# A change to a kernel

A Trainium2 kernel in raw Bass. Each change is traced through the code before it is run; then its result is given, and at the end why.

## The inputs

From the reference program:

~~~python
D_MODEL = 1024
BATCH = 1
SEQ = 512
DEPTH = 2
CHUNK = 64
N_META = 16
PAD_FRONT = 128 - N_META
Q_BLOCK = 128
NORM_EPS = 1e-6
NEG_INF = -1e30
A_HEADS = 8
A_DIM = 64
IDX_HEADS = 8
IDX_DIM = 64
IDX_SCALE = (IDX_DIM ** -0.5) * (IDX_HEADS ** -0.5)
TOPK_MAX = 256
B_HEADS = 4
B_DK = 64
B_DV = 128
GLA_GATE_RANK = 16
GLA_TAU = 16.0
C_HEADS = 4
C_DK = 64
C_DV = 128
ROPE_BASE = 10000.0
D_HEADS = 8
D_DIM = 64
REL_BUCKETS = 32
REL_MAX_DIST = 128
SPLIT_AB = (A_HEADS * A_DIM, A_HEADS * A_DIM, A_HEADS * A_DIM, A_HEADS * A_DIM,
            IDX_HEADS * IDX_DIM, IDX_DIM, IDX_HEADS,
            B_HEADS * B_DK, B_HEADS * B_DK, B_HEADS * B_DV, B_HEADS * B_DV, GLA_GATE_RANK)
SPLIT_CD = (C_HEADS * C_DK, C_HEADS * C_DK, C_HEADS * C_DV, C_HEADS * C_DV,
            D_HEADS * D_DIM, D_HEADS * D_DIM, D_HEADS * D_DIM, D_HEADS * D_DIM)
W_AB = sum(SPLIT_AB)
W_CD = sum(SPLIT_CD)
MIX_AB = A_HEADS * A_DIM + B_HEADS * B_DV
N_EVEN = (DEPTH + 1) // 2
def setup_inputs(seed=0):
    out = dict(first_inputs(seed))
    for name, value in second_inputs(seed + 1).items():
        if name != "x":
            out[name + "_2"] = value
    return out
def setup_inputs(seed=0):
    import zlib
    import numpy as np
    out = dict(_drawn_inputs(seed))
    spreads = {}
    factors = {'rel_bias': 6.849,
     'a_q_a_norm_2': 8.0,
     'a_kv_a_norm_2': 6.006,
     'a_q_head_norm_2': 8.0,
     'a_k_head_norm_2': 8.0,
     'ffn2_norm_2': 8.0,
     'a_pool_scale_2': 7.666}
    for name, (base, spread) in spreads.items():
        noise = np.random.default_rng([zlib.crc32(name.encode()), seed]).standard_normal(out[name].shape)
        drawn = base * np.exp(spread * noise) if base else spread * noise
        out[name] = __import__('jax').numpy.asarray(drawn.astype(out[name].dtype))
    for name, factor in factors.items():
        out[name] = (out[name] * factor).astype(out[name].dtype)
    return out
~~~

## The kernel

This version passes the check below. Parts that the changes do not touch are left out, as marked.

~~~python
import numpy as np
import concourse.bass as bass
from concourse import mybir
from contextlib import ExitStack
F32 = mybir.dt.float32
F32R = mybir.dt.float32r
BF16 = mybir.dt.bfloat16
ALU = mybir.AluOpType
ACT = mybir.ActivationFunctionType
AX = mybir.AxisListType
P = 128
D = 1024
KT = D // P
SEQ = 512
# ... lines 15 to 21 left out
BC = 256
# ... lines 23 to 38 left out
QT, QN = KT // 2, SEQ // 2
LEFT = ("A11", "S1", "S2", "S4", "S3", "A12", "A22")
RIGHT = ("B11", "T1", "T2", "B22", "T3", "B21", "T4")
ACCUMULATOR = (0, 1, 0, 1, 0, 2, 0)
T_ORDER = ("T1", "T4", "T2", "T3")
# ... lines 44 to 112 left out
class Block:
    def __init__(self, weight, rows, cols, evac, form="F", bank=None):
        self.weight, self.rows, self.cols, self.evac, self.form, self.bank = weight, rows, cols, evac, form, bank
        self.kts = rows[1] // P
def weight_plan():
    blocks, first = [], {}
    def add(name, weight, layer, row0, nrows, col0, ncols, evac, form="F", bank=None):
        first[name] = len(blocks)
        for c in range(col0, col0 + ncols, BC):
            w = min(BC, col0 + ncols - c)
            n = (NT + (form == "T1")) if form[0] == "T" else -(-w // P) * (1 + (form == "H"))
            j = n * ((c - col0) // BC)
            blocks.append(Block((weight, layer), (row0, nrows), [(c, w, 0)], evac * n, form, bank[j:j + n] if bank else None))
# ... lines 126 to 184 left out
    for b in blocks:
        b.unit0 = unit
        for i, e in enumerate(b.evac):
# ... lines 188 to 191 left out
            bank = b.bank[i] if b.bank else (unit + 2) % 4
            taken = (bank, bank + 1) if b.form == "W" else (0, 1, 2) if b.form == "S" else (bank,)
            slots.append((e, a if e == "A" else d, bank, sorted({held[x] for x in taken if x in held}) if b.form != "S" or i == 0 else []))
# ... lines 195 to 201 left out
def evacs_before(b, engine):
    return sum(x[0] == engine for x in UNITS[:units_before(b)])
# ... lines 204 to 206 left out
for _b, _blk in enumerate(BLOCKS):
# ... lines 208 to 213 left out
def program(nc, inp, const_in, buckets_in, out, bias_line):
    ctx = ExitStack()
    sems = {}
    def S(name):
        if name not in sems:
            sems[name] = ctx.enter_context(nc.semaphore(name))
        return sems[name]
    ps = ctx.enter_context(nc.psum_tensor("ps", [P, 8, 512], F32))
    def at(name, off, shape, dtype=F32):
        assert off % 8 == 0
        return nc.alloc_sbuf_tensor_at(name, shape, dtype, offset=SBUF0 + 4 * off)
    H = at("H", 0, [P, KT, T])
    raw = at("raw", 4224, [P, 2, KT, BC])
    wh = at("wh", 8320, [P, 2, KT, BC], F32R)
    wl = at("wl", 12416, [P, 2, KT, BC], F32R)
    XA, XB = 16512, 20736
# ... lines 230 to 235 left out
    def const(name, c0=0, n=None, rows=P):
# ... lines 237 to 279 left out
    weighed = at("weighed", XA, [P, 512])
    factors = at("factors", XA + 512, [P, 512])
# ... lines 282 to 285 left out
    pt = at("pt", XB, [P, 4, 5 * P])
    bm_first = at("bm_first", 44184, [P, 2, META + 2 * P])
    NH1 = at("NH1", XA, [P, KT, T], F32R)
    NL1 = at("NL1", XB, [P, KT, T], F32R)
# ... lines 290 to 297 left out
    att1 = at("att1", 38880, [P, 2, 2, P])
    ob1 = at("ob1", 39392, [P, 2, 512])
    stat1 = at("stat1", 40416, [P, 2, 6, LH])
    dgT = at("dgT", 28352, [P, 4, SEQ])
    weight = at("weight", 30400, [P, 2, 1792])
    soft = at("soft", 33984, [P, 2, 1152])
    soft_lo = at("soft_lo", 33984, [P, 2, 1152], F32R)
    soft_hi = at("soft_hi", 36288, [P, 2, 1024], F32R)
    suffix_r = at("suffix_r", 51584, [P, P], F32R)
    minus_r = at("minus_r", 51712, [P, P], F32R)
    later = at("later", 38336, [P, 2, 1152])
    dqT = at("dqT", 40640, [P, 4, SEQ])
    dkT = at("dkT", 42688, [P, 4, T])
    MHs = at("MHs", 40640, [P, 4, SEQ], F32R)
    MLs = at("MLs", 42688, [P, 4, T], F32R)
    dv = at("dv", 44800, [P, NT + 1, 512])
    MHr = at("MHr", 47360, [P, 4, SEQ], F32R)
    MLr = at("MLr", 49408, [P, 4, SEQ], F32R)
    K[3] = at("K3", 47360, [P, CONST_DATA[3].shape[1]])
# ... lines 317 to 324 stand in the diff
    head_gain = at("head_gain", 29552, [P, 2, MQK])
    GH = at("GH", GA + 40, [P, KT, SEQ], F32R)
    GL = at("GL", GB - 88, [P, KT, SEQ], F32R)
    both = at("both", 29744, [P, SEQ])
    lath = at("lath", 29744, [P, 5, SEQ], F32R)
    latl = at("latl", 32304, [P, 5, SEQ], F32R)
    ut = at("ut", 34864, [P, 4, SEQ])
    qlat = at("qlat", 36912, [P, 3, SEQ])
    kvlat = at("kvlat", 38448, [P, 2, SEQ])
    kr = at("kr", 39472, [ROPE, SEQ])
    kvtok = at("kvtok", 39984, [P, NT, 1024])
    krt = at("krt", 44080, [P, NT, ROPE])
    qtab = at("qtab", 44208, [P, 4, NT, ROPE // 2])
    ktab = at("ktab", 44464, [P, 4, NT, ROPE // 2])
    rl = at("rl", 44720, [P, 2 * NT])
    kss = at("kss", 44728, [P, NT])
    gain_at_row = at("gain_at_row", 44736, [MQK, 2])
    lat_squares = at("lat_squares", 51032, [P, 2, SEQ])
    qtT = at("qtT", XA, [P, HEADS, SEQ])
    qtok = at("qtok", XB, [P, NT, HEADS * MQK])
    sq = at("sq", 23808, [P, HEADS * MQK])
    qroot = at("qroot", 24832, [P, NT, HEADS])
    kroot = at("kroot", 24864, [P, NT, HEADS])
    mmx = at("mmx", 24896, [P, 2 + 2 * HEADS, 1])
    ropet = at("ropet", 28016, [P, 4, HEADS, ROPE // 2])
    ktT = at("ktT", 29744, [P, HEADS, SEQ])
    mlg = at("mlg", 33840, [P, 2, SEQ])
    mpt = at("mpt", 34864, [P, 4, SEQ])
    ksq = at("ksq", 34864, [P, NT, HEADS * HD])
    ktok = at("ktok", 36912, [P, 2, HEADS * MQK])
    mweighed = at("mweighed", 38448, [P, 512])
# ... lines 356 to 368 stand in the diff
    rsq = at("rsq", 32824, [P, SEQ])
    xo = at("xo", 29744, [P, NT, D])
    xcols = slice(META, T)
    order = ["ab", "cd", "ffn0", "mla", "qlat", "kvlat", "ffn1", "ffn2", "conv", "ffn3"]
    LATE = ["ab", "cd", "ffn0", "mla", "ffn1", "ffn2", "conv", "ffn3"]
    LATE_GAIN = {"ab": ROW_AT["norm_g"], "cd": ROW_AT["norm_g"] + 8, "ffn0": NROWS, "mla": ROW_AT["mix_norm_2"], "ffn1": ROW_AT["ffn2_norm_2"],
                 "ffn2": ROW_AT["ffn1_norm_2"] + 8, "conv": ROW_AT["mix_norm_2"] + 8, "ffn3": ROW_AT["ffn2_norm_2"] + 8}
    mixh = lambda m: MH[:, m, :]
    mixl = lambda m: ML[:, m, :]
    mixparts = {"gla": lambda m: (MH[:, m:m + 4, :], ML[:, m:m + 4, :]), "dsa": lambda m: (MH[:, m:m + 4, :], ML[:, m:m + 4, :]),
                "ret": lambda m: (MHr, MLr),
                "mla": lambda m: (GH[:, m:m + 4, :], GL[:, m:m + 4, :])}
    tiles_before, roots_before = {}, {}
    tiles = roots = 0
    for i_, name in enumerate(order):
        tiles_before[name], roots_before[name] = (i_, tiles), roots
        tiles += {"qlat": 3, "kvlat": 2}.get(name, KT)
        roots += 2 if name == "ffn0" else 1
# ... lines 387 to 392 left out
    for i_, blk in enumerate(BLOCKS):
# ... lines 394 to 396 left out
    def load_block(sp, b):
        blk = BLOCKS[b]
        if b >= 2:
            sp.wait_ge(S("weights_low"), LOW_BEFORE[b - 1])
        w = inp[blk.weight[0]][blk.weight[1]]
        r0, nr = blk.rows
        for c0, n, to in blk.cols:
            src = w[r0:r0 + nr, c0:c0 + n].rearrange("(k p) c -> p k c", p=P)
            sp.dma_start(raw[:, b % 2, 0:blk.kts, to:to + n], src).then_inc(S(f"raw_ready_{b % 2}"), 16)
    def blk_cols(b):
        blk = BLOCKS[b]
        c0, n, to = blk.cols[-1]
        return to + n
    def seven_raw(b, name):
        row, col = int(name[1]) - 1, int(name[2]) - 1
        return raw[:, b % 2, QT * col:QT * col + QT, P * row:P * row + P]
    def seven_full(b, name):
        return seven_raw(b, name) if name[0] == "A" else ssum[:, int(name[1]) - 1, :, :]
    def seven_left(b, name, tile, extra):
        if name[0] == "A":
# ... lines 417 to 427 stand in the diff
        nc.gpsimd.tensor_tensor(ssum[:, 0, :, :], seven_raw(b, "A21"), seven_raw(b, "A22"), ALU.add).then_inc(S("gate_sum"), 1)
    def seven_sums_dve(dve, b):
        n = SEVENS.index(b)
        dve.wait_ge(S("gate_sum"), 2 * n + 1)
        nc.vector.tensor_tensor(ssum[:, 1, :, :], seven_raw(b, "A22"), ssum[:, 2, :, :], ALU.subtract).then_inc(S("gate_mix"), 1)
        dve.wait_ge(S("gate_mix"), 2 * n + 1)
        nc.vector.tensor_tensor(ssum[:, 3, :, :], seven_raw(b, "A12"), ssum[:, 1, :, :], ALU.subtract).then_inc(S("gate_mix"), 1)
    def seven_high(act, b):
        n = SEVENS.index(b)
        act.wait_ge(S(f"raw_ready_{b % 2}"), RAWC[b])
        act.wait_ge(S("unit_done"), units_before(b - 1))
        for name in LEFT:
            if name == "S1":
                act.wait_ge(S("gate_sum"), 2 * n + 2)
            elif name == "S2":
                act.wait_ge(S("gate_mix"), 2 * n + 1)
            elif name == "S4":
                act.wait_ge(S("gate_mix"), 2 * n + 2)
            nc.scalar.activation(seven_left(b, name, wh, swh), seven_full(b, name), ACT.Copy).then_inc(S("weights_high"), 1)
    def seven_low(pool, b):
        for j, name in enumerate(LEFT):
            pool.wait_ge(S("weights_high"), HIGH_BEFORE[b] + j + 1)
            nc.gpsimd.tensor_tensor(seven_left(b, name, wl, swl), seven_full(b, name), seven_left(b, name, wh, swh).bitcast(F32),
                                    ALU.subtract).then_inc(S("weights_low"), 1)
    def seven_pe(pe, b, f, first):
        u, n = BLOCKS[b].unit0, SEVENS.index(b)
        for j, (left, right) in enumerate(zip(LEFT, RIGHT)):
            pe.wait_ge(S("weights_low"), LOW_BEFORE[b] + j + 1)
            if left == "A11":
                wait_slot(pe, u)
            elif left in ("S2", "S4", "S3"):
                pe.wait_ge(S("gate_copy"), 3 * n + ("S2", "S4", "S3").index(left) + 1)
            elif left == "A22":
# ... lines 461 to 472 stand in the diff
                last.then_inc(S("gate_product"), 1)
    def seven_copy(act, b):
# ... lines 475 to 496 stand in the diff
            nc.scalar.activation(bf[:, m, :], H[:, m, META:T], ACT.Copy, scale=gain[:, g0 + m:g0 + m + 1]).then_inc(S("formed_base"), 1)
    def formed_sums_dve(dve, f, names):
        b = lambda row, col: bf[:, QT * row - QT:QT * row, QN * col - QN:QN * col]
        t = lambda name: tsum[:, T_ORDER.index(name), :, :]
        sums = {"T1": (b(1, 2), b(1, 1), 1), "T3": (b(2, 2), b(1, 2), 1), "T2": (b(2, 2), t("T1"), 1), "T4": (b(2, 1), t("T2"), 3)}
        dve.wait_ge(S("formed_base"), KT * f + KT)
        for name in names:
            p0, p1, after = sums[name]
            if name in ("T2", "T4"):
                dve.wait_ge(S("formed_sum"), 4 * f + after)
            nc.vector.tensor_tensor(t(name), p0, p1, ALU.subtract).then_inc(S("formed_sum"), 1)
    def formed_high_act(act, f):
        act.wait_ge(S("formed_sum"), 4 * f + 4)
        for j in range(4):
            nc.scalar.activation(thi[:, j, :, :], tsum[:, j, :, :], ACT.Copy).then_inc(S("formed_high"), 1)
    def formed_low_dve(dve, f, parts):
        for j in parts:
            dve.wait_ge(S("formed_high"), 4 * f + j + 1)
            nc.vector.tensor_tensor(tlo[:, j, :, :], tsum[:, j, :, :], thi[:, j, :, :].bitcast(F32), ALU.subtract).then_inc(S("formed_low"), 1)
    def split_high(act, b):
# ... lines 517 to 525 left out
        nc.scalar.activation(wh[:, b % 2, 0:k, 0:w], raw[:, b % 2, 0:k, 0:w], ACT.Copy).then_inc(S("weights_high"), 1)
    def split_first_high(act, h):
        ks = slice(4 * h, 4 * h + 4)
        act.wait_ge(S("raw_ready_0" if h else "raw_first"), 16)
        nc.scalar.activation(wh[:, 0, ks, :], raw[:, 0, ks, :], ACT.Copy).then_inc(S("weights_high" if h else "first_high"), 1)
    def split_low(pool, b):
# ... lines 532 to 538 left out
        for k0 in range(0, k, 2):
            if b == 0 and k0 % 4 == 0:
                pool.wait_ge(S("weights_high" if k0 else "first_high"), 1)
            ks = slice(k0, min(k, k0 + 2))
            nc.gpsimd.tensor_tensor(wl[:, b % 2, ks, 0:w], raw[:, b % 2, ks, 0:w], wh[:, b % 2, ks, 0:w].bitcast(F32), ALU.subtract).then_inc(S("weights_low"), 1)
    def wait_slot(pe, u):
        for v in UNITS[u][3]:
            e, n = UNITS[v][0:2]
            pe.wait_ge(S("evac_act" if e == "A" else "evac_dve"), n)
    def gemm_k(pe, b, i, k, hi, lo):
        blk = BLOCKS[b]
        s, total = b % 2, blk_cols(b)
        bank = bank_of(blk.unit0 + i)
        for n, (w, x) in enumerate(((wh, hi), (wh, lo), (wl, hi))):
            start, stop = k == 0 and n == 0, k == blk.kts - 1 and n == 2
            if blk.form == "W":
                m0, m1 = i * P, min(total, i * P + P)
                for h in range(2):
                    last = nc.tensor.matmul(ps[0:m1 - m0, bank + h, 0:T // 2], w[:, s, k, m0:m1],
                                            x(k)[:, h * (T // 2):(h + 1) * (T // 2)], start=start, stop=stop)
            elif blk.form == "H":
                m0, c0 = i // 2 * P, i % 2 * (T // 2)
                last = nc.tensor.matmul(ps[:, bank, 0:T // 2], w[:, s, k, m0:m0 + P], x(k)[:, c0:c0 + T // 2], start=start, stop=stop)
            elif blk.form == "F":
                m0, m1 = i * P, min(total, i * P + P)
                last = nc.tensor.matmul(ps[0:m1 - m0, bank, 0:SEQ], w[:, s, k, m0:m1], x(k), start=start, stop=stop)
            else:
                c0, n_tok = token_tile(i) if blk.form == "T1" else (i * P, P)
                last = nc.tensor.matmul(ps[0:n_tok, bank, 0:total], x(k)[:, c0:c0 + n_tok], w[:, s, k, 0:total], start=start, stop=stop)
        if k == blk.kts - 1:
            last.then_inc(S("unit_done"), 1)
    def gemm_halves(pe, b, hi, lo, ready):
# ... lines 571 to 576 left out
        for h in range(2):
            ready(pe, h)
            for i in range(2):
                bank = bank_of(blk.unit0 + i)
                o = ps[:, bank + h, 0:w] if wide else ps[:, bank, h * w:(h + 1) * w]
                for k in range(blk.kts):
                    for n, (weights, x) in enumerate(((wh, hi), (wh, lo), (wl, hi))):
# ... lines 584 to 608 left out
    H_READY = {"cd": evacs_before(FIRST["out_dsa"], "D"), "ffn0": evacs_before(FIRST["out_sb"], "D"),
               "mla": evacs_before(FIRST["mla_in"], "D") - KT, "ffn1": evacs_before(FIRST["mla_out"], "D"),
               "ffn2": evacs_before(FIRST["ffn2"], "D") - KT, "conv": evacs_before(FIRST["conv_in"], "D") - KT,
               "ffn3": evacs_before(FIRST["conv_out"], "D")}
    def late_src(name, m):
        return H[:, m, :] if name in ("ab", "cd") else H[:, m, META:T]
    def late_pair(name, m):
        return (NH1[:, m, :], NL1[:, m, :]) if name in ("ab", "cd") else (NH2[:, m, :], NL2[:, m, :])
    def late_square_at(name, m):
        return tmp[:, m % 2, 0:T] if name in ("ab", "cd") else ps[:, 6 + m % 2, :]
    def late_high(act, name, m):
# ... lines 620 to 624 left out
        else:
            act.wait_ge(S("evac_dve"), H_READY[name] + m + 1)
        nc.scalar.activation(late_pair(name, m)[0], late_src(name, m), ACT.Copy, scale=g).then_inc(S("norm_high"), 1)
# ... lines 628 to 708 left out
        step(dve, nc.vector.scalar_tensor_tensor(out=H[:, m, META:T], in0=H[:, m, META:T], scalar=gain[:, ROW_AT["final_g"] + m:ROW_AT["final_g"] + m + 1],
                                                 in1=rstd[:, 0:SEQ], op0=ALU.mult, op1=ALU.mult))
# ... lines 711 to 719 left out
    def lat_act(act, m):
        n = tiles_before["qlat"][1] + m
        act.wait_ge(S("evac_dve"), UNITS[BLOCKS[FIRST["mla_in"]].unit0 + LAT_UNIT[m]][1])
        nc.scalar.activation(lath[:, m, :], lat_src(m), ACT.Copy, scale=lat_gain(m)).then_inc(S("norm_high"), 1)
# ... lines 724 to 760 left out
    def step(eng, ins):
        key = "dve_step" if eng is dve_e[0] else "act_step" if eng is act_e[0] else "pool_step"
        chain[key] = chain.get(key, 0) + 1
        ins.then_inc(S(key), 1)
        eng.wait_ge(S(key), chain[key])
# ... lines 766 to 772 left out
        c0, n = token_tile(tile)
# ... lines 774 to 785 left out
        c0, n = token_tile(tile)
# ... lines 787 to 791 left out
    def gate_act(act, tag, i, tile0, tile, off=0):
        c0, n = token_tile(tile)
# ... lines 794 to 796 left out
        nc.scalar.activation(mixparts[tag](tile0)[0][:, :, c0:c0 + n], t4, ACT.Copy).then_inc(S(tag + "_mix_high"), 1)
# ... lines 798 to 833 left out
    def soft_pe(pe, A, ready):
# ... lines 835 to 869 left out
        def values(i):
# ... lines 871 to 880 left out
            for x, kt in enumerate(kts):
# ... lines 882 to 994 left out
    def soft_act(act, A, ready):
# ... lines 996 to 1009 left out
        def turned(i):
# ... lines 1011 to 1015 left out
            nc.scalar.activation(A.probs(i)[:, 0:t * P], ps[:, A.turn_at[i % len(A.turn_at)], 0:t * P], ACT.Copy).then_inc(S(tg + "_turned_out"), 1)
# ... lines 1017 to 1032 left out
    def ffn_act(act, f):
# ... lines 1034 to 1037 left out
        for b0, t0, pairs in ffn_blocks(f):
            if BLOCKS[b0].form == "S":
                seven_copy(act, b0)
            for p_ in range(pairs):
# ... lines 1042 to 1044 left out
                for i in range(2):
                    act.wait_ge(S("evac_dve"), UNITS[u + i][1])
                    nc.scalar.activation(sg[:, i, :], sg[:, i, :], ACT.Silu).then_inc(S("gate_silu"), 1)
                if BLOCKS[b0 + 2 * p_].form != "S" and t0 + p_:
                    split_high(act, b0 + 2 * p_ + 2)
                for i in range(2):
# ... lines 1051 to 1053 left out
                    nc.scalar.activation(GH[:, 2 * p_ + i, :], tmp[:, i, 0:SEQ], ACT.Copy).then_inc(S("hidden_high"), 1)
# ... lines 1055 to 1062 left out
    def ffn_dve(dve, f):
        late_scale_dve(dve, f"ffn{f}")
        r = both[:, :] if f == 0 else rstd[:, 0:SEQ]
        for b0, t0, pairs in ffn_blocks(f):
            for p_ in range(pairs):
# ... lines 1068 to 1074 left out
                else:
                    for i in range(2):
# ... lines 1077 to 1079 left out
                        nc.vector.tensor_tensor(sg[:, i, :], ps[:, bank_of(u + i), :], r, ALU.mult).then_inc(S("evac_dve"), 1)
# ... lines 1081 to 1087 left out
                for i in range(2):
                    dve.wait_ge(S("unit_done"), u + i + 3)
                    nc.vector.tensor_tensor(tmp[:, i, 0:SEQ], ps[:, bank_of(u + 2 + i), :], r, ALU.mult).then_inc(S("evac_dve"), 1)
                    dve.wait_ge(S("evac_dve"), UNITS[u + 2 + i][1])
                    dve.wait_ge(S("gate_silu"), 16 + done + i + 1)
                    nc.vector.tensor_tensor(tmp[:, i, 0:SEQ], sg[:, i, :], tmp[:, i, 0:SEQ], ALU.mult).then_inc(S("hidden"), 1)
# ... lines 1094 to 1099 left out
            for m in range(KT):
                u = BLOCKS[b0 + 2 * pairs].unit0 + m
                dve.wait_ge(S("unit_done"), u + 1)
                nc.vector.scalar_tensor_tensor(out=H[:, m, META:T], in0=ps[:, bank_of(u), :], scalar=0.5, in1=H[:, m, META:T],
                                               op0=ALU.mult, op1=ALU.add).then_inc(S("evac_dve"), 1)
# ... lines 1105 to 1112 left out
    def ffn_pe(pe, f):
        n2, l2, g2, gl2 = (lambda m: NH2[:, m, :]), (lambda m: NL2[:, m, :]), (lambda m: GH[:, m, :]), (lambda m: GL[:, m, :])
# ... lines 1115 to 1125 left out
    M_IN, Q_UP, KV_UP, P_OUT, M_OUT, F1 = (FIRST[n] for n in ("mla_in", "q_up", "kv_up", "out_pool", "mla_out", "ffn1"))
# ... lines 1127 to 1131 left out
    MLA_ENDS = [3, 7, 11, 15]
    def out_pool_dve(dve, u):
        b, x = out_pool[u]
        dve.wait_ge(S("unit_done"), BLOCKS[b].unit0 + x + 1)
        nc.vector.tensor_tensor(H[:, u, META:T], ps[:, bank_of(BLOCKS[b].unit0 + x), :], H[:, u, META:T], ALU.add).then_inc(S("evac_dve"), 1)
    def mla_between(eng, i):
        if eng is act_e[0] and i == 2:
            split_high(eng, P_OUT + 3)
        if i - 1 in MLA_ENDS:
            u = 4 + MLA_ENDS.index(i - 1)
            if eng is dve_e[0]:
                out_pool_dve(eng, u)
            elif u % 2:
                split_high(act_e[0], out_pool[u][0] + 2)
    mla = Soft("mla", [1, 2, 3, 4], lambda h, c0, n: qtT[0:MQK, h, c0:c0 + n], lambda h, c0, n: ktT[0:MQK, h, c0:c0 + n],
               lambda kt, h: kvtok[:, kt - 1, h * P + HD:(h + 1) * P], lambda t: P * t, lambda t, n, h: qroot[0:n, t - 1, h:h + 1],
               lambda dve, i, t, h, n, w: const("causal", SEQ - P * t, w), META, mlg, mpt, mweighed, mfactors, mmx, None, 4, False, ((0, 1), (4, 6), None, (5, 7)),
               None, mla_between, one_bank=True, negated=True)
# ... lines 1150 to 1161 stand in the diff
        sp.wait_ge(S("out_stored"), 16 * NT)
    def second_pool(pool):
        for b in range(FIRST["second"], len(BLOCKS)):
            split_low(pool, b)
    def second_act(act):
        ffn_act(act, 0)
        late_root_act(act, "mla")
        lat_act(act, 0)
        lat_act(act, 1)
        split_high(act, M_IN + 2)
        lat_act(act, 2)
        split_high(act, M_IN + 3)
        lat_act(act, 3)
        lat_act(act, 4)
        split_high(act, M_IN + 4)
        split_high(act, M_IN + 5)
        lat_root_act(act)
        act.wait_ge(S("kr_turned"), 1)
        nc.scalar.activation(krt[:, :, :], ps[:, 5, 0:NT * ROPE].rearrange("p (t e) -> p t e", t=NT), ACT.Copy).then_inc(S("kr_out"), 1)
        split_high(act, M_IN + 6)
        act.wait_ge(S("parts_ready"), 3)
        def up_evict(b):
            for i in range(NT):
# ... lines 1185 to 1190 left out
                nc.scalar.activation(dst, ps[:, bank_of(u), 0:BC], ACT.Copy, scale=r).then_inc(S("evac_act"), 1)
            split_high(act, b + 2)
        def q_square(j):
            act.wait_ge(S("evac_act"), evacs_before(P_OUT, "A"))
# ... lines 1195 to 1197 left out
        def heads_out(n):
            dst, which, j = (ktT, 1, n) if n < NT else (qtT, 0, n - NT)
            act.wait_ge(S("head_turned"), 2 * n + 2)
            for g in range(2):
                nc.scalar.activation(dst[0:MQK, 4 * g:4 * g + 4, j * P:(j + 1) * P], ps[0:MQK, 4 + 2 * (n % 2) + g, :].rearrange("p (h c) -> p h c", h=4),
                                     ACT.Copy, scale=gain_at_row[:, which:which + 1]).then_inc(S("head_out"), 1)
        for g in range(4):
            up_evict(KV_UP + g)
        for g in range(4):
            act.wait_ge(S("pool_scaled"), g + 1)
            nc.scalar.activation(GH[:, g, :], tmp[:, g % 2, 0:SEQ], ACT.Copy).then_inc(S("pool_high"), 1)
        up_evict(Q_UP)
        act.wait_ge(S("evac_act"), evacs_before(Q_UP, "A"))
# ... lines 1211 to 1240 left out
        for q in range(4):
            for j in range(3):
                b = C_IN + 3 * q + j
                if j == 2:
                    for i in range(2):
                        act.wait_ge(S("evac_dve"), UNITS[BLOCKS[b].unit0 + i][1])
                        nc.scalar.activation(GH[:, 2 * q + i, :], tmp[:, i, 0:SEQ], ACT.Copy).then_inc(S("conv_high"), 1)
# ... lines 1248 to 1250 left out
    def rope_tables_dve(dve):
        half = ROPE // 2
        dve.wait_ge(S("side_in"), 160)
# ... lines 1254 to 1256 left out
        for which, tab in ((0, qtab), (1, ktab)):
            for x, (name, g0) in enumerate((("mcos", HD), ("msin", HD + half), ("mcos", HD + half), ("msin", HD))):
# ... lines 1259 to 1300 left out
    def pool_dve(dve, g):
        dve.wait_ge(S("evac_dve"), evacs_before(Q_UP, "D") - 3 + g)
        src = ut[:, g, :]
        for l in range(g + 1):
            s = 1 << l
            dst = sg[:, l % 2, :]
# ... lines 1307 to 1322 left out
    def second_dve(dve):
# ... lines 1324 to 1326 left out
        def in_evict(x):
            u = BLOCKS[M_IN].unit0 + x
            n = ROPE if x == 3 else P
            dst = kr[:, :] if x == 3 else ut[:, x - 6, :] if x >= 6 else lat_src(LAT_UNIT.index(x))
            dve.wait_ge(S("unit_done"), u + 1)
            nc.vector.tensor_tensor(dst, ps[0:n, bank_of(u), :], rstd[0:n, 0:SEQ], ALU.mult).then_inc(S("evac_dve"), 1)
        for x in range(6):
            in_evict(x)
            if x in LAT_UNIT:
                lat_dve(dve, LAT_UNIT.index(x))
# ... lines 1337 to 1366 left out
        for q in range(4):
            for i in range(2):
# ... lines 1369 to 1372 left out
                nc.vector.tensor_tensor(gcb[:, i, :], ps[:, bank_of(u - 2), :], rsq[:, :], ALU.mult).then_inc(S("evac_dve"), 1)
            for i in range(2):
# ... lines 1375 to 1378 left out
                dve.wait_ge(S("evac_dve"), UNITS[u - 2][1])
                nc.vector.tensor_tensor(cu[:, i, 2:SEQ + 2], gcb[:, i, :], ps[:, bank_of(u), :], ALU.mult).then_inc(S("evac_dve"), 1)
                dve.wait_ge(S("evac_dve"), UNITS[u][1])
# ... lines 1382 to 1387 left out
            for i in range(2):
# ... lines 1389 to 1393 left out
                nc.vector.tensor_tensor(tmp[:, i, 0:SEQ], cy[:, i, :], ps[:, bank_of(u), :], ALU.mult).then_inc(S("evac_dve"), 1)
# ... lines 1395 to 1402 left out
    def second_pe(pe):
        ffn_pe(pe, 0)
        n2, l2, g2, gl2 = (lambda m: NH2[:, m, :]), (lambda m: NL2[:, m, :]), (lambda m: GH[:, m, :]), (lambda m: GL[:, m, :])
        for b in range(M_IN, M_IN + 4):
            gemm(pe, b, n2, l2, late_ready(pe, "mla") if b == M_IN else None, "mla" if b == M_IN else None)
        lat_sum_pe(pe)
        pe.wait_ge(S("evac_dve"), UNITS[BLOCKS[M_IN].unit0 + 3][1])
# ... lines 1410 to 1412 left out
        gemm(pe, M_IN + 4, n2, l2)
# ... lines 1414 to 1418 left out
        pe.wait_ge(S("side_in"), 160)
# ... lines 1420 to 1422 left out
        for g in range(4):
            nc.tensor.matmul(ps[:, 4 + g, :], wpool[:, g, :], ut[:, g, :], start=True, stop=True).then_inc(S("pool_mixed"), 1)
# ... lines 1425 to 1444 left out
        pe.wait_ge(S("evac_act"), evacs_before(P_OUT, "A"))
# ... lines 1446 to 1460 left out
        pe.wait_ge(S("evac_dve"), evacs_before(M_OUT, "D"))
# ... lines 1462 to 1471 left out
        for g in range(2 * NT):
# ... lines 1473 to 1475 left out
            for k in range(4):
                if g < 2:
                    pe.wait_ge(S("evac_dve"), UNITS[len(UNITS) - KT + k0 + k][1])
# ... lines 1479 to 1489 left out
    def dsa_unit_ends():
        ends, done, x = [], 0, 0
        for i, n in enumerate(DSA_KSTEPS):
# ... lines 1493 to 1498 left out
    def dsa_evict_dve(dve, n):
# ... lines 1500 to 1503 left out
        else:
            j = 2 * (b - OG) + x
            dve.wait_ge(S("unit_done"), u + 1)
            nc.vector.tensor_tensor(halves(H[:, j, :], T), banks(bank_of(u), T), halves(H[:, j, :], T), ALU.add).then_inc(S("evac_dve"), 1)
# ... lines 1508 to 1517 left out
    def dsa_between(eng, i):
        if eng is dve_e[0] and i <= LATE_ROUNDS:
            next(dsa.rounds, None)
        for n, end in enumerate(DSA_ENDS):
# ... lines 1522 to 1537 left out
    def dsa_spare(i):
        if i == 4 * HEADS:
            pe_e[0].wait_ge(S("evac_dve"), evacs_before(FIRST["out_dsa"], "D"))
# ... lines 1541 to 1561 left out
    GLA_FILL = [[x for n, x in enumerate(aq + ak) if sum(GLA_KSTEPS[:i]) < 8 * (n + 1) <= sum(GLA_KSTEPS[:i + 1])] for i in range(len(GLA_KSTEPS))]
    def index_pe(pe, steps):
        pe.wait_ge(S("evac_act"), evacs_before(FIRST["bv"], "A"))
        pe.wait_ge(S("evac_dve"), 1)
        for n in range(NT * PAIRS):
# ... lines 1567 to 1570 left out
            for x in range(2):
                for h in range(2):
                    r = slice(h * HD, h * HD + HD)
# ... lines 1574 to 1578 left out
            if n == 0:
                pe.wait_ge(S("evac_dve"), 2)
# ... lines 1581 to 1586 left out
        pe.wait_ge(S("side_in"), 16)
# ... lines 1588 to 1682 left out
    def ab_act(act, b, i):
# ... lines 1684 to 1686 left out
        if name == "iq":
            act.wait_ge(S("unit_done"), u + 1)
            nc.scalar.activation(iqT[:, m, :], ps[:, bank_of(u), :], ACT.Copy).then_inc(S("evac_act"), 1)
        elif name in ("av", "bv"):
# ... lines 1691 to 1696 left out
            nc.scalar.activation(dst, ps[0:n, bank_of(u), 0:BC], ACT.Copy, scale=rtok[0:n, i:i + 1]).then_inc(S("evac_act"), 1)
        elif name in ("ag", "bg"):
            g = {"ag": agT, "bg": bgT}[name][:, m, :]
            act.wait_ge(S("evac_dve"), UNITS[u][1])
# ... lines 1701 to 1703 left out
    def ab_dve(dve, b, i):
# ... lines 1705 to 1710 left out
        if name == "aq":
            c = slice(m % 2 * halfT, (m % 2 + 1) * halfT)
            nc.vector.scalar_tensor_tensor(out=aqT[:, m // 2, c], in0=ps[:, bank_of(u), 0:halfT], scalar=HD ** -0.5, in1=rstd[:, c],
                                           op0=ALU.mult, op1=ALU.mult).then_inc(S("evac_dve"), 1)
            return
        if name == "ak":
            c = slice(m % 2 * halfT, (m % 2 + 1) * halfT)
            nc.vector.tensor_tensor(akT[:, m // 2, c], ps[:, bank_of(u), 0:halfT], rstd[:, c], ALU.mult).then_inc(S("evac_dve"), 1)
# ... lines 1719 to 1721 left out
        nc.vector.scalar_tensor_tensor(out=halves(dst, T), in0=banks(bank_of(u), T, n), scalar=HD ** -0.5 if name == "bq" else 1.0,
                                       in1=halves(rstd[0:n, :], T), op0=ALU.mult, op1=ALU.mult).then_inc(S("evac_dve"), 1)
    def cd_name(b):
        return [n for n in ("cq", "ck", "cv", "cg", "dk", "dq0", "dv0", "dg0", "dq1", "dv1", "dg1", "out_ret") if FIRST[n] <= b][-1]
    def cd_act(act, b, i):
        name = cd_name(b)
        u = BLOCKS[b].unit0 + i
        if name in ("cv", "dv0", "dv1"):
# ... lines 1730 to 1733 left out
            nc.scalar.activation(dst[0:n, i, c0:c0 + BC], ps[0:n, bank_of(u), 0:BC], ACT.Copy, scale=rtok[0:n, i:i + 1]).then_inc(S("evac_act"), 1)
        elif name in ("cg", "dg0", "dg1"):
            g = cgT[:, 2 * (b - FIRST["cg"]) + i, :] if name == "cg" else dgT[:, 2 * int(name[-1]) + i, :]
            act.wait_ge(S("evac_dve"), UNITS[u][1])
# ... lines 1738 to 1740 left out
    def cd_dve(dve, b, i):
# ... lines 1742 to 1746 left out
        if name == "out_ret":
            m = 2 * (b - FIRST["out_ret"]) + i
            nc.vector.tensor_tensor(H[:, m, META:T], ps[:, bank_of(u), :], H[:, m, META:T], ALU.add).then_inc(S("evac_dve"), 1)
        elif name in ("ck", "dk"):
            dst = {"ck": ckT, "dk": dkT}[name][:, 2 * (b - FIRST[name]) + i, :]
            nc.vector.scalar_tensor_tensor(out=halves(dst, T), in0=banks(bank_of(u), T), scalar=HD ** -0.5 if name == "ck" else 1.0,
                                           in1=halves(rstd[:, :], T), op0=ALU.mult, op1=ALU.mult).then_inc(S("evac_dve"), 1)
        else:
            dst, m = {"cq": (cqT, 0), "cg": (cgT, 2 * (b - FIRST["cg"])), "dq0": (dqT, 0), "dq1": (dqT, 2), "dg0": (dgT, 0), "dg1": (dgT, 2)}[name]
            nc.vector.scalar_tensor_tensor(out=dst[:, m + i, :], in0=ps[:, bank_of(u), :], scalar=HD ** -0.5 if name in ("dq0", "dq1") else 1.0,
                                           in1=rstd[:, META:T], op0=ALU.mult, op1=ALU.mult).then_inc(S("evac_dve"), 1)
# ... lines 1758 to 1766 left out
    def rotate_pe(pe):
        pe.wait_ge(S("evac_dve"), evacs_before(FIRST["cv"], "D"))
# ... lines 1769 to 1830 left out
    def keys_act(act, L):
        for t in range(NT + 1):
            n = token_tile(t)[1]
            act.wait_ge(S(L.tag + "_keys_turned"), t + 1)
            if L.zeta:
                for h in range(LH):
                    z = const("zeta" if t else "zeta_meta", h, 1, n)
                    ins = nc.scalar.activation(L.kh[0:n, t, h * HD:(h + 1) * HD], ps[0:n, 4 + t % 4, h * HD:(h + 1) * HD], ACT.Copy, scale=z)
            else:
                ins = nc.scalar.activation(L.kh[0:n, t, :], ps[0:n, 4 + t % 4, 0:256], ACT.Copy)
# ... lines 1841 to 1850 left out
    def lin_pe(pe, L, steps):
        tg = L.tag
        pe.wait_ge(S(tg + "_keys_out"), NT + 1)
        def begin(i):
# ... lines 1855 to 1857 left out
            if k >= 0:
                if k:
                    pe.wait_ge(S(tg + "_att_out"), k)
                for h in range(2):
                    r = slice(h * HD, h * HD + HD)
# ... lines 1863 to 1877 left out
        for i in range(L.first, NL_):
# ... lines 1879 to 1893 left out
            for ci in range(2 if t else 0):
                pe.wait_ge(S(tg + "_state"), state_of(i, ci))
                x0 = c0 - L.off + ci * CH
                for h in range(2):
                    r = slice(h * HD, h * HD + HD)
                    last = nc.tensor.matmul(ps[ci * CH:(ci + 1) * CH, 3 + h, 0:P], L.q_state[r, p_, x0:x0 + CH],
                                            L.state[r, (2 * t - 2 + ci) % 3, p_, h * P:(h + 1) * P], start=False, stop=True, skip_group_check=True)
# ... lines 1901 to 1959 left out
    def lin_act(act, L):
        tg = L.tag
        for i in range(L.first, NL_):
# ... lines 1963 to 1971 left out
            for h in range(2):
                hh = 2 * p_ + h
                ins = nc.scalar.activation(L.ob[0:n, t % 2, hh * P:(hh + 1) * P], ps[0:n, 3 + h, 0:P], ACT.Copy, accum_out=st[:, 0, hh:hh + 1])
# ... lines 1975 to 1993 left out
    def sb_rows(n):
        p, h, part = sb_task(n)
        return slice(h * HD, h * HD + META) if part == 3 else slice(0, P)
    def sb_pe(pe, steps):
        def z(f):
            p = f // 2
            for g in range(2):
# ... lines 2001 to 2006 left out
                for i, at_, w in tiles:
                    k0, kn = token_tile(i)
                    for h in range(2):
                        r = slice(h * HD, h * HD + HD)
                        rows = slice(h * HD, h * HD + META) if part == 3 else slice(0, P)
                        last = nc.tensor.matmul(ps[rows, 2 * g + h, at_:at_ + w], dkT[r, p, k0:k0 + kn], dqT[r, p, SEQ - w:SEQ],
                                                start=at_ == 0, stop=True, skip_group_check=True)
# ... lines 2014 to 2017 left out
                for h in range(2):
                    for i, at_, w in tiles:
                        last = nc.tensor.matmul(ps[:, 2 * g + h, at_:at_ + P], ident16[:, :], mask16[:, :], start=False, stop=True, skip_group_check=True)
                    last.then_inc(S("sb_z"), 1)
        def sums(f, between):
            for j in range(4):
# ... lines 2024 to 2033 left out
                nc.tensor.matmul(o[:, 0:b - a], suffix_r[:, :], soft_hi[:, h, a - P:b - P], start=False, stop=False, skip_group_check=True)
                nc.tensor.matmul(o[:, 0:b - a], suffix_r[:, :], soft_lo[:, h, a:b], start=False, stop=False, skip_group_check=True)
                if part == 0:
                    nc.tensor.matmul(o[:, 256:384], minus_r[:, :], soft_hi[:, h, 0:P], start=False, stop=False, skip_group_check=True)
                    last = nc.tensor.matmul(o[:, 256:384], minus_r[:, :], soft_lo[:, h, P:2 * P], start=False, stop=True, skip_group_check=True)
                elif part == 1:
                    pe.wait_ge(S("sb_later"), 6 * p + h + 1)
                    last = nc.tensor.matmul(o[:, 128:384], const("minus_one"), later[:, h, 640:896], start=False, stop=True, skip_group_check=True)
                else:
                    pe.wait_ge(S("sb_later"), 6 * p + 2 + h + 1)
                    last = nc.tensor.matmul(o[:, 128:512], const("minus_one"), later[:, h, 128:512], start=False, stop=True, skip_group_check=True)
# ... lines 2045 to 2049 left out
            for x in (0, 256):
                for h in range(2):
# ... lines 2052 to 2054 left out
                    nc.tensor.matmul(ps[r, 2 + h, x:x + 256], const("suffix")[r, r], soft[r, h, a + x:a + x + 256], start=False, stop=False, skip_group_check=True)
            pe.wait_ge(S("sb_later"), 6 * p + 6)
            for x in (0, 256):
                for h in range(2):
                    r = sb_rows(4 * f + 2 + h)
                    last = nc.tensor.matmul(ps[r, 2 + h, x:x + 256], const("minus_one", 0, META), later[:, h, a + x:a + x + 256], start=False, stop=True, skip_group_check=True)
# ... lines 2061 to 2162 left out
    def sb_act(act):
# ... lines 2164 to 2180 left out
        def high_soft(n):
# ... lines 2182 to 2184 left out
            nc.scalar.activation(soft_hi[:, h, a - P:b - P], soft_of(n), ACT.Copy).then_inc(S("sb_soft_high"), 1)
        def high(p):
            act.wait_ge(S("sb_gated"), p + 1)
            nc.scalar.activation(MHs[:, p, :], tmp[:, p % 2, 0:SEQ], ACT.Copy).then_inc(S("sb_mix_high"), 1)
# ... lines 2189 to 2215 left out
    def out_tail_dve(dve, b0, wide, after):
        for m in range(KT):
# ... lines 2218 to 2223 left out
            ins.then_inc(S("evac_dve"), 1)
# ... lines 2225 to 2236 left out
    def _(sp):
        sp.dma_start(xm[:, :], inp["meta_tokens"]).then_inc(S("const_in"), 16)
        sp.dma_start(K[0][:, :], const_in[0]).then_inc(S("const_in"), 16)
        sp.dma_start(onehot[:, :], buckets_in).then_inc(S("bias_in"), 16)
        sp.dma_start(rb[:, :], inp["rel_bias"]).then_inc(S("bias_in"), 16)
        for t in range(NT):
            sp.dma_start(xt[:, t, :], inp["x"][0, t * P:(t + 1) * P, :]).then_inc(S(f"x_in_{t}"), 16)
        for h in range(2):
            src = inp["w_in_ab"][0][h * D // 2:(h + 1) * D // 2, BLOCKS[0].cols[0][0]:BLOCKS[0].cols[0][0] + BC].rearrange("(k p) c -> p k c", p=P)
            sp.dma_start(raw[:, 0, 4 * h:4 * h + 4, :], src).then_inc(S("raw_ready_0" if h else "raw_first"), 16)
        load_block(sp, 1)
        sp.dma_start(gate_w2[:, :], inp["gla_gate_w2"][0]).then_inc(S("side_in"), 16)
        for b in range(2, 4):
            load_block(sp, b)
        sp.wait_ge(S("bias_rows"), 2)
        sp.dma_start(bias_line, line[:, :]).then_inc(S("bias_stored"), 16)
        for b in range(4, FIRST["ag"] + 1):
            load_block(sp, b)
        load_block(sp, FIRST["ag"] + 1)
        sp.wait_ge(S("bias_stored"), 16)
        sp.wait_ge(S("gla_mix_low"), NT + 1)
        sp.dma_start(strip[:, :, :], bass.AP(bias_line.tensor, bias_line.offset, [[1, P], [BIAS_SPAN, HEADS], [1, T]])).then_inc(S("side_in"), 16)
        for b in range(FIRST["ag"] + 2, C0 + 2):
            load_block(sp, b)
        sp.wait_ge(S("unit_done"), units_before(C0))
        sp.dma_start(K[1][:, :], const_in[1]).then_inc(S("side_in"), 16)
        sp.dma_start(K[3][:, :], const_in[3]).then_inc(S("side_in"), 16)
        for b in range(C0 + 2, FIRST["second"] + 2):
            load_block(sp, b)
        second_sp(sp)
    @block.gpsimd
    def _(pool):
        for b in range(OG + 1):
            split_low(pool, b)
        for i in range(HEADS, 5 * HEADS):
            t, h = dsa.steps[i]
            if i == HEADS:
                pool.wait_ge(S("side_in"), 32)
# ... lines 2275 to 2283 left out
            if i in (9, 13, 17, 23):
                split_low(pool, OG + 1 + (9, 13, 17, 23).index(i))
# ... lines 2286 to 2289 left out
    def _(act):
        act_e[0] = act
        for name, n in ROWS:
            src = inp[name]
# ... lines 2294 to 2300 left out
        for t in range(NT - 1):
            act.wait_ge(S("turned_in"), 2 * t + 3)
            nc.scalar.activation(H[:, 4:8, META + t * P:META + (t + 1) * P], ps[:, 4 + (2 * t + 2) % 4, :].rearrange("p (k n) -> p k n", k=4),
                                 ACT.Copy).then_inc(S("h_done_act"), 1)
# ... lines 2305 to 2315 left out
        nc.scalar.activation(line[:, 0:512], ps[0:HEADS, 5, :], ACT.Copy).then_inc(S("bias_rows"), 1)
        nc.scalar.activation(line[:, 512:BIAS_SPAN], ps[0:HEADS, 6, 0:BIAS_SPAN - 512], ACT.Copy).then_inc(S("bias_rows"), 1)
# ... lines 2318 to 2351 left out
    def _(dve):
# ... lines 2353 to 2378 left out
        for n, _ in enumerate(topk_steps(dve, (0, 1))):
# ... lines 2380 to 2397 left out
        soft_dve(dve, dsa, lambda e: e.wait_ge(S("side_in"), 32))
        out_tail_dve(dve, OG + 4, True, "cd")
        late_scale_dve(dve, "cd")
        dve.wait_ge(S("side_in"), 64)
# ... lines 2402 to 2415 left out
    def _(pe):
# ... lines 2417 to 2467 left out
        pe.wait_ge(S("evac_act"), evacs_before(FIRST["bg"], "A"))
        pe.wait_ge(S("evac_dve"), evacs_before(FIRST["aq"], "D"))
# ... lines 2470 to 2478 left out
        pe.wait_ge(S("evac_act"), evacs_before(FIRST["ag"], "A"))
# ... lines 2480 to 2491 left out
        for b in range(C0, FIRST["dq0"]):
            if b == FIRST["cv"] + 1:
                pe.wait_ge(S("side_in"), 64)
# ... lines 2495 to 2507 left out
        pe.wait_ge(S("evac_act"), evacs_before(FIRST["dv0"], "A"))
        pe.wait_ge(S("evac_dve"), evacs_before(FIRST["dq0"], "D"))
# ... lines 2510 to 2520 left out
def kernel(**inputs):
# ... lines 2522 to 2524 left out
    arrays, inp = {}, {}
    for name in inputs:
        a = np.ascontiguousarray(inputs[name])
        arrays["in_" + name] = a
        inp[name] = nc.dram_tensor("in_" + name, a.shape, F32, kind="ExternalInput").ap()
    for name, a in (("const0", CONST_DATA[0]), ("const1", CONST_DATA[1]), ("const2", CONST_DATA[2]), ("const3", CONST_DATA[3]), ("buckets", BUCKETS)):
        arrays["in_" + name] = a
        inp[name] = nc.dram_tensor("in_" + name, a.shape, F32, kind="ExternalInput").ap()
    out = nc.dram_tensor("out_0", (1, SEQ, D), F32, kind="ExternalOutput").ap()
    bias_line = nc.dram_tensor("bias_line", (HEADS, BIAS_SPAN), F32, kind="Internal").ap()
    with program(nc, inp, [inp[f"const{i}"] for i in range(4)], inp["buckets"], out, bias_line):
# ... lines 2536 to 2538 left out
~~~

## The check

Each version is built for the chip and then run in the instruction-level simulator with its race detector on. The run must end, and the outputs must be finite and agree with the reference within bounds. A version can fail by a data race, a semaphore race, a deadlock, NaN or inf, wrong values, a read of memory that it has not written, or a refusal by the build. The simulator fills memory that was never written with NaN and refuses most reads of bytes that still belong to an earlier tile. The race detector takes semaphore waits and drains, with what follows from them, as order. Queue order serves between TensorE's matmuls and transposes, except in the row-tile case below; on another engine it does not order a compute instruction's write after an earlier compute instruction's read, whatever the distance. It also counts as data races, when nothing orders them, two engines on one PSUM bank and 32-partition quadrant, reads included; two matmuls from different row tiles of one tiling mode into one bank and quadrant; and two Pool instructions in which different Q7 cores both read or both write the same 16 partitions, the cores being counted from each operand's start partition. A wait on an engine's compute instruction covers its earlier compute instructions. Most reads of SBUF or PSUM bytes last written under another tensor's name are refused, padding included.

## Change 1, to the kernel above

~~~diff
--- before.py
+++ after.py
@@ -317,8 +317,8 @@
     soft_square = at("soft_square", 51584, [P, 512])
     ident16 = at("ident16", 51456, [P, P], BF16)
     mask16 = at("mask16", 51520, [P, P], BF16)
-    NH2 = at("NH2", XA, [P, KT, SEQ], F32R)
-    NL2 = at("NL2", XB, [P, KT, SEQ], F32R)
+    N2 = at("N2", XA, [P, 2, XB - XA], F32R)
+    NH2, NL2 = (N2[:, x, 0:KT * SEQ].rearrange("p (k c) -> p k c", k=KT) for x in range(2))
     K[2] = at("K2", S0, [P, CONST_DATA[2].shape[1]])
     sg = at("sg", 28016, [P, 2, SEQ])
     wpool = at("wpool", 29040, [P, 4, P])
@@ -356,13 +356,13 @@
     mfactors = at("mfactors", 38960, [P, 512])
     krr = at("krr", 39472, [P, NT, ROPE])
     bf = at("bf", 34432, [P, KT, SEQ])
-    thi = at("thi", 34432, [P, 4, QT, QN], F32R)
     tsum = at("tsum", 30336, [P, 4, QT, QN])
-    tlo = at("tlo", 30336, [P, 4, QT, QN], F32R)
     swh = at("swh", 38528, [P, 3, QT, P], F32R)
     swl = at("swl", 40064, [P, 3, QT, P], F32R)
     ssum = at("ssum", 41600, [P, 4, QT, P])
-    xs = at("xs", 43648, [P, 3, QN])
+    xs = [at("xs0", 43648, [P, SEQ]), at("xs1", 44160, [P, SEQ]), at("xs2", 29040, [P, SEQ])]
+    tparts = at("tparts", 30336, [P, 2, 4 * QT * QN], F32R)
+    tlo, thi = (tparts[:, x, :].rearrange("p (j k c) -> p j k c", j=4, k=QT) for x in range(2))
     gcb = at("gcb", 29744, [P, 2, SEQ])
     cu = at("cu", 30768, [P, 2, SEQ + 2])
     cy = at("cy", 31800, [P, 2, SEQ])
@@ -417,11 +417,15 @@
             row, col = int(name[1]) - 1, int(name[2]) - 1
             return tile[:, b % 2, QT * col:QT * col + QT, P * row:P * row + P]
         return tile[:, b % 2, 0:QT, P:2 * P] if name == "S1" else extra[:, int(name[1]) - 2, :, :]
-    def seven_right(name, plain, formed):
+    def seven_both(name, k):
         if name[0] == "B":
             row, col = int(name[1]) - 1, int(name[2]) - 1
-            return plain[:, QT * row:QT * row + QT, QN * col:QN * col + QN]
-        return formed[:, T_ORDER.index(name), :, :]
+            c0 = (QT * row + k) * SEQ + QN * col
+            return N2[:, :, c0:c0 + QN]
+        c0 = (T_ORDER.index(name) * QT + k) * QN
+        return tparts[:, :, c0:c0 + QN]
+    def seven_high_part(name, k):
+        return seven_both(name, k)[:, 0 if name[0] == "B" else 1, :]
     def seven_sums_pool(pool, b):
         pool.wait_ge(S(f"raw_ready_{b % 2}"), RAWC[b])
         nc.gpsimd.tensor_tensor(ssum[:, 2, :, :], seven_raw(b, "A11"), seven_raw(b, "A21"), ALU.subtract).then_inc(S("gate_sum"), 1)
@@ -461,12 +465,12 @@
                 pe.wait_ge(S("gate_mid"), n + 1)
             if first and right[0] == "T":
                 pe.wait_ge(S("formed_low"), 4 * f + T_ORDER.index(right) + 1)
-            o = ps[:, ACCUMULATOR[j], 0:QN]
+            o = ps[:, ACCUMULATOR[j], :]
             for k in range(QT):
-                for x, (w, e, plain, formed) in enumerate(((wh, swh, NH2, thi), (wh, swh, NL2, tlo), (wl, swl, NH2, thi))):
-                    last = nc.tensor.matmul(o, seven_left(b, left, w, e)[:, k, :], seven_right(right, plain, formed)[:, k, :],
-                                            start=left in ("A11", "S1", "A12") and k == 0 and x == 0,
-                                            stop=k == QT - 1 and x == 2, skip_group_check=True)
+                nc.tensor.matmul(o.rearrange("p (a b) -> p a b", a=2), seven_left(b, left, wh, swh)[:, k, :], seven_both(right, k),
+                                 start=left in ("A11", "S1", "A12") and k == 0, stop=False, skip_group_check=True)
+                last = nc.tensor.matmul(o[:, 0:QN], seven_left(b, left, wl, swl)[:, k, :], seven_high_part(right, k),
+                                        start=False, stop=k == QT - 1, skip_group_check=True)
             if left in ("A12", "A22"):
                 last.then_inc(S("unit_done"), 1)
             else:
@@ -475,22 +479,32 @@
         n = SEVENS.index(b)
         for x, bank in enumerate((0, 1, 0)):
             act.wait_ge(S("gate_product"), 5 * n + x + 1)
-            nc.scalar.activation(xs[:, x, :], ps[:, bank, 0:QN], ACT.Copy).then_inc(S("gate_copy"), 1)
+            nc.scalar.activation(xs[x][:, :], ps[:, bank, :], ACT.Copy).then_inc(S("gate_copy"), 1)
     def seven_dve(dve, b, r):
         n, u = SEVENS.index(b), BLOCKS[b].unit0
+        a, z = slice(0, QN), slice(QN, SEQ)
+        add = lambda o, x, y: nc.vector.tensor_tensor(o, x, y, ALU.add)
         dve.wait_ge(S("gate_product"), 5 * n + 4)
         dve.wait_ge(S("gate_copy"), 3 * n + 3)
-        step(dve, nc.vector.tensor_tensor(ps[:, 1, 0:QN], ps[:, 1, 0:QN], xs[:, 2, :], ALU.add))
+        add(ps[:, 1, a], ps[:, 1, a], xs[2][:, a])
+        step(dve, add(xs[2][:, z], ps[:, 1, z], xs[2][:, z]))
         dve.wait_ge(S("gate_product"), 5 * n + 5)
-        nc.vector.tensor_tensor(ps[:, 1, QN:SEQ], ps[:, 0, 0:QN], xs[:, 1, :], ALU.add).then_inc(S("gate_mid"), 1)
+        add(ps[:, 1, z], ps[:, 0, a], xs[1][:, a])
+        add(xs[1][:, z], ps[:, 0, z], xs[1][:, z]).then_inc(S("gate_mid"), 1)
+        add(ps[:, 1, a], ps[:, 1, a], xs[2][:, z])
         dve.wait_ge(S("gate_mid"), n + 1)
+        add(ps[:, 1, z], ps[:, 1, z], xs[1][:, z])
         dve.wait_ge(S("unit_done"), u + 1)
-        step(dve, nc.vector.tensor_tensor(ps[:, 2, 0:QN], ps[:, 2, 0:QN], xs[:, 0, :], ALU.add))
-        nc.vector.tensor_tensor(sg[:, 0, 0:QN], ps[:, 2, 0:QN], r[:, 0:QN], ALU.mult)
-        nc.vector.tensor_tensor(sg[:, 0, QN:SEQ], ps[:, 1, 0:QN], r[:, QN:SEQ], ALU.mult).then_inc(S("evac_dve"), 1)
+        add(ps[:, 2, a], ps[:, 2, a], xs[0][:, a])
+        step(dve, add(xs[0][:, z], ps[:, 2, z], xs[0][:, z]))
+        step(dve, add(ps[:, 2, a], ps[:, 2, a], xs[0][:, z]))
+        nc.vector.tensor_tensor(sg[:, 0, a], ps[:, 2, a], r[:, a], ALU.mult)
+        nc.vector.tensor_tensor(sg[:, 0, z], ps[:, 1, a], r[:, z], ALU.mult).then_inc(S("evac_dve"), 1)
         dve.wait_ge(S("unit_done"), u + 2)
-        nc.vector.tensor_tensor(sg[:, 1, 0:QN], ps[:, 0, 0:QN], r[:, 0:QN], ALU.mult)
-        nc.vector.tensor_tensor(sg[:, 1, QN:SEQ], ps[:, 1, QN:SEQ], r[:, QN:SEQ], ALU.mult).then_inc(S("evac_dve"), 1)
+        step(dve, nc.vector.tensor_copy(xs[0][:, a], ps[:, 0, z]))
+        step(dve, add(ps[:, 0, a], ps[:, 0, a], xs[0][:, a]))
+        nc.vector.tensor_tensor(sg[:, 1, a], ps[:, 0, a], r[:, a], ALU.mult)
+        nc.vector.tensor_tensor(sg[:, 1, z], ps[:, 1, z], r[:, z], ALU.mult).then_inc(S("evac_dve"), 1)
     def formed_base_act(act, f, tiles):
         g0 = LATE_GAIN[f"ffn{f}"]
         for m in tiles:
@@ -1150,12 +1164,14 @@
     def second_sp(sp):
         sp.wait_ge(S("unit_done"), units_before(FIRST["second"]))
         sp.dma_start(K[2][:, :], const_in[2]).then_inc(S("side_in"), 16)
-        sp.dma_start(wpool[:, :, :], inp["a_w_pool_2"][0].rearrange("g c d -> c g d")).then_inc(S("side_in"), 16)
         for i, name in enumerate(("a_q_head_norm_2", "a_k_head_norm_2")):
             sp.dma_start(head_gain[:, i, :], inp[name][0:1, :].broadcast_to([P, MQK])).then_inc(S("side_in"), 16)
             sp.dma_start(gain_at_row[0:HD, i:i + 1], inp[name][0:1, 0:HD].rearrange("a d -> d a")).then_inc(S("side_in"), 16)
         for b in range(FIRST["second"] + 2, len(BLOCKS)):
             load_block(sp, b)
+            if b == M_IN:
+                sp.wait_ge(S("evac_dve"), evacs_before(M_IN, "D") - KT)
+                sp.dma_start(wpool[:, :, :], inp["a_w_pool_2"][0].rearrange("g c d -> c g d")).then_inc(S("side_in"), 16)
         for t in range(NT):
             sp.wait_ge(S("out_copied"), 2 * t + 2)
             sp.dma_start(out[0, t * P:(t + 1) * P, :], xo[:, t, :]).then_inc(S("out_stored"), 16)
~~~

### Trace

1. The hunks in order.
 - NH2 and NL2 become views of `N2`, [P, 2, 4224] at XA.
 - `thi` and `tlo` become views of `tparts`, [P, 2, 4096] at 30336. `xs` becomes three 512-word tensors at 43648, 44160 and 29040.
 - `seven_right` becomes `seven_both` and `seven_high_part`.
 - `seven_pe` issues one 512-column and one 256-column matmul per k, into banks 0, 1 and 2.
 - `seven_copy` copies whole banks.
 - `seven_dve` folds the upper halves in. It uses gate_mid, dve_step and evac_dve.
 - The `wpool` DMA moves behind `load_block(sp, M_IN)`, with a wait on evac_dve. It increments side_in.

2. Are the N2 views on the old bytes? XB - XA = 20736 - 16512 = 4224. View 0 is words 16512 to 20608 and view 1 is 20736 to 24832, as before. The 128 words of padding per half are never addressed: for B22 and k = 3, c0 = (4+3)*512 + 256 = 3840, and c0 + 256 = 4096. `qroot` at 24832 lies in that padding, but no N2 access touches it. For k = 0, B21 gives c0 = 4*512 = 2048, which is row 4, column 0, as the old slice did. All writes to `NH2` and `NL2` through `late_pair` now carry the name N2, and the readers do too.

3. tparts: 4*QT*QN = 4*4*256 = 4096. `tlo` is 30336 to 34432 and `thi` is 34432 to 38528, the old places, and `swh` starts at 38528. The index (j*4 + k)*256 matches the rearrangement "(j k c)". `tsum` is still a separate name over the low half. Could PE read it under the wrong name? `formed_low_dve` writes `tlo[:, j]` over tsum[j], and PE waits `formed_low` at 4f + index + 1. The high part was written before, because that DVE instruction waited on formed_high. Closed.

4. The products. For B operands the pair order is (high, low), for T operands (low, high). `seven_high_part` takes 0 for B and 1 for T, so wl always meets the high part. The wide matmul gives wh*first in columns 0:256 and wh*second in 256:512; the narrow one adds wl*high to 0:256. The lower and upper half added together are the old three terms. The moving operand is 2*256 = 512 columns, the TensorE limit, and the output is exactly one 2 KiB bank. Both access patterns have shape [P, 2, 256], and steps 4224 and 4096 fit 16 bits. Legal.

5. Accumulation bits. `start` is set for A11 (bank 0), S1 (bank 1) and A12 (bank 2), at k = 0, on the wide matmul only. According to the Trainium skill's PSUM page, that clears the bank's bits and sets those of the written columns, here all 512. S2, S3 and A22 add on bank 0, S4 on bank 1. The DVE writes into bank 1 come after S4, the last PE write there in this block, so no PE sum uses them. The next block's S1 starts afresh.

6. `seven_copy`: bank 0 after A11, bank 1 after S1, bank 0 after S2. PE enters S2, S4 and S3 only after gate_copy 3n+1, 3n+2 and 3n+3. So the wider reads meet no PE write to the same bank: while ACT reads bank 1, PE can be in bank 0 only.

7. `seven_dve`, values, with each bank's full value being a + z. The first add gives ps1[a] += xs2[a]; the stepped one gives xs2[z] = ps1[z] + xs2[z]. After gate_product 5n+5, ps1[z] = ps0[a] + xs1[a] and xs1[z] = ps0[z] + xs1[z]. Then ps1[a] += xs2[z] yields S1+S4+copy2 in full, and ps1[z] += xs1[z] yields S3's sum plus copy1 in full. Bank 2 gets both halves and both halves of xs0. Bank 0 after A22 gets its z half through xs0[a]. All four quarters equal the old formulas.

8. `seven_dve`, ordering. Does writing ps1[z] race the read of ps1[z]? The read is the stepped instruction, and `eng.wait_ge(S(key), chain[key])` stands between. Its wait also covers the earlier ps1[a] write, read by the third bank 1 add. That add carries no increment; its result is read by `sg[:, 0, z]`, after three later DVE steps' worth of waits? Corrected in step 9.

9. Two steps, not three, stand between: those on xs0[z] and ps2[a]. Either covers the earlier add. `wait_ge(gate_mid, n+1)` covers both writes read by add(ps1[z], ps1[z], xs1[z]). The first bank 2 add is covered by the following step before ps2[a] is read again. `tensor_copy(xs0[:, a])` overwrites words read before a step, and the next add waits for the copy. Every add has at most one PSUM input, as VectorE requires.

10. Bank sharing. gate_mid now sits on the second read of bank 0, and a wait on it covers the first. PE waits gate_mid n+1 before A22 writes bank 0. After gate_mid DVE uses bank 1, bank 2 only after unit_done u+1, and bank 0 only after u+2. PE is in bank 2 or 0 in that time. Could a following unit enter bank 1 too early? `taken` is (0, 1, 2) for form S, and the new accesses all precede the same evac_dve increments as the old reads of those banks; the last still reads ps1[z].

11. Reuse of xs in the next S block: ACT writes xs0 after gate_product. PE gave that after `wait_slot`, whose held banks include 0, last released by the second evac_dve. The late xs0 accesses precede that increment. Ordered.

12. Space: xs0 is 43648 to 44160, xs1 44160 to 44672, xs2 29040 to 29552. xs1 covers qtab (44208 to 44464) and most of ktab (44464 to 44720), and stops before rl at 44720. Are the tables live? The old xs reached 43648 + 768 = 44416 and already covered part of qtab, and one function, `rope_tables_dve`, writes both. It therefore cannot run before ffn0's S blocks in a version that gives right values. MLs and dkT (42688 to 44800) feed work done before the first gate_product. xs2 ends exactly at head_gain and starts exactly after sg. It lies on dgT too, whose gating reads lead through MHs to out_sb on PE, ahead of ffn0.

13. xs2 and wpool share all 512 words. The DMA waits `evac_dve` at `evacs_before(M_IN, "D") - KT`. The last KT evacuations before M_IN are the final down projection (`for m in range(KT)`), so all gate and up evacuations are done, and with them every xs2 read and write of ffn0. wpool is read by PE after `pe.wait_ge(S("side_in"), 160)`. In ffn1, ACT writes xs2 only after a PE product later than the pool matmuls.

14. side_in count: gate_w2 16, strip 32, K1 48, K3 64, K2 80, four gain DMAs 144, wpool 160. The full count is still 160, so waits at 160 still mean all ten. Can a cycle arise? SP stalls after loading M_IN, and the awaited evacuations need only blocks below M_IN, all loaded by then. A wait for 160 inside ffn0 would deadlock. The printed ones are PE's before the pool matmuls and DVE's in `rope_tables_dve`, which step 12 places after the S blocks. Its call line is left out, and so are parts of `ffn_dve` and `ffn_act`.

15. Weighing. The arithmetic closes, the DVE chain has a wait at each dependency, and no bank is shared. The riskiest new access is the wpool DMA onto xs2, closed by `sp.wait_ge(S("evac_dve"), evacs_before(M_IN, "D") - KT)`. The remaining doubt is an unseen early wait on side_in or an unseen tensor in the grown ranges. The forecast is that the version passes.

Verdict before the run: it passes the check (chance of passing: 86 in 100).

### Result

The version passed the check. It also gave the right result on a Trainium2 chip.

## Why change 1 passed

A near version read memory that it had not written, or went out of bounds:

~~~text
RuntimeError: Attempt to read data for sbuf tensor N2_184 (id: 141) accessed memory that's potentially conflicting with
  - NH2_136 (line 224, 
~~~

From that version to this one:

~~~diff
--- before.py
+++ after.py
@@ -318,6 +318,6 @@
     ident16 = at("ident16", 51456, [P, P], BF16)
     mask16 = at("mask16", 51520, [P, P], BF16)
-    NH2 = at("NH2", XA, [P, KT, SEQ], F32R)
-    NL2 = at("NL2", XB, [P, KT, SEQ], F32R)
+    N2 = at("N2", XA, [P, 2, XB - XA], F32R)
+    NH2, NL2 = (N2[:, x, 0:KT * SEQ].rearrange("p (k c) -> p k c", k=KT) for x in range(2))
     K[2] = at("K2", S0, [P, CONST_DATA[2].shape[1]])
     sg = at("sg", 28016, [P, 2, SEQ])
@@ -357,13 +357,11 @@
     krr = at("krr", 39472, [P, NT, ROPE])
     bf = at("bf", 34432, [P, KT, SEQ])
-    thi = at("thi", 34432, [P, 4, QT, QN], F32R)
     tsum = at("tsum", 30336, [P, 4, QT, QN])
-    tlo = at("tlo", 30336, [P, 4, QT, QN], F32R)
     swh = at("swh", 38528, [P, 3, QT, P], F32R)
     swl = at("swl", 40064, [P, 3, QT, P], F32R)
     ssum = at("ssum", 41600, [P, 4, QT, P])
     xs = [at("xs0", 43648, [P, SEQ]), at("xs1", 44160, [P, SEQ]), at("xs2", 29040, [P, SEQ])]
-    N2 = at("N2", XA, [P, 2, XB - XA], F32R)
-    tparts = at("tparts", 30336, [P, 2, 4096], F32R)
+    tparts = at("tparts", 30336, [P, 2, 4 * QT * QN], F32R)
+    tlo, thi = (tparts[:, x, :].rearrange("p (j k c) -> p j k c", j=4, k=QT) for x in range(2))
     gcb = at("gcb", 29744, [P, 2, SEQ])
     cu = at("cu", 30768, [P, 2, SEQ + 2])
~~~

The place where this could most easily have broken is the name under which the normed activations are written. `late_high` writes its high part through `late_pair`, which returns `NH2[:, m, :]` and `NL2[:, m, :]`, while `seven_both` reads `N2[:, :, c0:c0 + QN]`.

The line that keeps it right is `NH2, NL2 = (N2[:, x, 0:KT * SEQ].rearrange(...) for x in range(2))`. Writer and reader then share one tensor. The offsets match too: view 1 starts at 16512 + 4224 = 20736, which is `XB`.

The near version kept `NH2` and `NL2` as their own `at(...)` tensors and added a second `N2` over the same words. The message names the pair: a read of `N2_184` on memory that conflicts with `NH2_136`. The deciding rule is the check's own: most reads of bytes last written under another tensor's name are refused. The near version had the same split with `thi` and `tlo` beside `tparts`. Its message as printed does not reach that pair, and a refusal there is not run. The passing version makes those views as well.

In the kernel before the change, `seven_right` read `NH2`, `NL2`, `thi` and `tlo` under their own names, so no conflict arose.

The trace in hindsight. The forecast was right. Steps 2 and 3 decided it: all writes to `NH2` and `NL2` through `late_pair` carry the name N2, and `thi` and `tlo` are views of `tparts`. Step 8 says "three later DVE steps' worth of waits"; there are two, on `xs[0][:, z]` and `ps[:, 2, a]`, as step 9 corrects. Step 14 says that a wait for 160 inside ffn0 would deadlock; that is too wide, since the `wpool` DMA does not wait for all of the final KT. Step 11 rests on `held`, which is left out, and steps 12 and 14 on unseen calls and parts of `ffn_dve` and `ffn_act`. The pass settles, for the simulator, the doubts about an early `side_in` wait and about tensors under the grown `xs` ranges. The chip result shows right values there, but a race need not show in one result.

To carry over. When two buffers are joined so that one operand can span both, check that every writer and reader reaches the bytes through the joined tensor or views of it, and that the joined stride equals the old distance between the buffers.
